# A change to a kernel

A Trainium2 kernel in Tile. Each change is traced through the code before it is run; then its result is given, and at the end why.

## The inputs

From the reference program:

~~~python
D_MODEL = 1024
BATCH = 1
SEQ = 256
DEPTH = 2
MLA_HEADS = 8
MLA_Q_RANK = 256
MLA_KV_RANK = 128
MLA_NOPE = 64
MLA_ROPE = 32
MLA_V = 64
MOBA_HEADS = 8
MOBA_HEAD_DIM = 64
MOBA_BLOCK = 256
MOBA_TOPK = 3
MOBA_Q_CHUNK = 32
RET_HEADS = 4
RET_QK_DIM = 64
RET_V_DIM = 128
RET_CHUNK = 128
RET_THETA = 10000.0
ROPE_THETA = 500000.0
PARTIAL_ROPE_DIV = 4
ATTN_Q_BLOCK = 128
D_FF = 4 * D_MODEL
NORM_EPS = 1e-6
GN_EPS = 1e-5
NEG_INF = -1e30
MOBA_W = MOBA_HEADS * MOBA_HEAD_DIM
RET_QK_W = RET_HEADS * RET_QK_DIM
RET_V_W = RET_HEADS * RET_V_DIM
MLA_OUT_W = MLA_HEADS * MLA_V
IN_SPLIT_SIZES = (MLA_Q_RANK, MLA_KV_RANK, MLA_ROPE,
                  MOBA_W, MOBA_W, MOBA_W,
                  RET_QK_W, RET_QK_W, RET_V_W, RET_V_W,
                  D_MODEL, D_MODEL, D_MODEL)
IN_COLS = sum(IN_SPLIT_SIZES)
IN_SPLIT_IDX = tuple(int(i) for i in np.cumsum(IN_SPLIT_SIZES)[:-1])
GRID_W = 64
PLE_DIM = 256
EPS = 1e-6
GLA_HEADS = 4
GLA_DK = 128
GLA_DV = 256
def setup_inputs(seed=0):
    out = dict(first_inputs(seed))
    for name, value in second_inputs(seed + 1).items():
        if name != "x":
            out[name + "_2"] = value
    return out
def setup_inputs(seed=0):
    import zlib
    import numpy as np
    out = dict(_drawn_inputs(seed))
    spreads = {}
    factors = {'mla_q_norm': 8.0,
     'mla_kv_norm': 5.047,
     'ret_gn_w': 3.911,
     'ret_gn_b': 3.734,
     'g_q_norm_2': 8.0,
     'g_k_norm_2': 8.0}
    for name, (base, spread) in spreads.items():
        noise = np.random.default_rng([zlib.crc32(name.encode()), seed]).standard_normal(out[name].shape)
        drawn = base * np.exp(spread * noise) if base else spread * noise
        out[name] = __import__('jax').numpy.asarray(drawn.astype(out[name].dtype))
    for name, factor in factors.items():
        out[name] = (out[name] * factor).astype(out[name].dtype)
    return out
~~~

## The kernel

This version passes the check below. Parts that the changes do not touch are left out, as marked.

~~~python
import math
import numpy as np
import concourse.bass as bass
import concourse.tile as tile
from concourse import mybir
F32 = mybir.dt.float32
F32R = mybir.dt.float32r
BF16 = mybir.dt.bfloat16
I32 = mybir.dt.int32
AF = mybir.ActivationFunctionType
ALU = mybir.AluOpType
AX = mybir.AxisListType
P = 128
D = 1024
NT = 2
SEQ = 256
EPS = 1e-6
RS = -0.5 * D**0.5
GN_EPS = 1e-5
NB = dict(wst=4, whi=16, wlo=16, F=10, A=8, N=6, row=3, aT=5, half=2)
NEG = -1e30
FFN = 2816
_C = {}
# ... lines 24 to 42 left out
NCONST = _off
# ... lines 44 to 46 left out
    def put(name, a):
        o, w = _C[name]
        out[:, o : o + w] = np.asarray(a, f).reshape(P, w)
# ... lines 50 to 55 left out
    def tables(dim, theta):
        e = (np.arange(0, dim, 2, dtype=f) / f(dim)).astype(f)
        inv = f(1.0) / np.power(np.float64(theta), e.astype(np.float64)).astype(f)
        ang = np.arange(SEQ, dtype=f)[:, None] * inv[None, :]
        return np.cos(ang), np.sin(ang)
    def by_token(a):
        return a.reshape(NT, P, -1).transpose(1, 0, 2)
# ... lines 63 to 82 left out
    def __new__(cls, both):
        self = super().__new__(cls, (both[:, :, 0], both[:, :, 1]))
        self.both = both
        return self
class _Chunk:
    def __init__(self, feed, key, w, K, cols, k0, per, reads):
        self.feed, self.key, self.w, self.K, self.cols, self.k0, self.per = feed, key, w, K, cols, k0, per
        self.width = sum(n for _, n in cols)
        self.ops = [None] * K
        self.left = [reads * min(per, K - u) for u in range(0, K, per)]
    def __getitem__(self, k):
        while self.ops[k] is None:
            self.feed.split_next()
        return self.ops[k]
    def read(self, k):
        u = k // self.per
        self.left[u] -= 1
        if not self.left[u]:
            self.feed.freed += 2 if self.per > 1 or self.width > 512 else 1
class _Feat:
    def __init__(self, chunk, f):
        self.chunk, self.f, self.K = chunk, f, chunk.K
    def __getitem__(self, k):
        ((h, l),) = self.chunk[k]
        return h[:, self.f : self.f + P], l[:, self.f : self.f + P]
    def read(self, k):
        self.chunk.read(k)
class _Feed:
    def __init__(self, net, specs):
        self.net = net
        self.chunks = [_Chunk(self, (w.tensor.name, w.offset, K, tuple(cols), k0), w, K, cols, k0, per, reads) for w, K, cols, k0, per, reads in specs]
        units = [(c, u) for c in self.chunks for u in range(0, c.K, c.per)]
        self.to_load, self.to_split, self.loaded = units[::-1], units[::-1], []
        self.chunks.reverse()
        self.free, self.freed, self.marks = NB["whi"], 0, []
    def take(self, key):
        c = self.chunks.pop()
        assert c.key == key, (c.key, key)
        return c
    def load_next(self):
        if self.to_load:
            c, k = self.to_load.pop()
            self.loaded.append(self.net.load(c.w, c.k0 + k, min(c.per, c.K - k), c.cols))
    def split_next(self):
        if not self.loaded:
            self.load_next()
        c, k = self.to_split.pop()
        ops = self.net.split_w(self.loaded.pop(0))
        c.ops[k : k + len(ops)] = ops
        self.free -= sum(len(o) for o in ops) if c.width > 512 else min(2, len(ops))
        while len(self.loaded) < NB["wst"] and self.to_load:
            self.load_next()
    def pump(self):
        if self.to_split and self.free >= 2:
            self.split_next()
    def step(self):
        self.free, self.freed = self.free + self.freed, 0
        self.marks = self.marks[-1:] + [self.net.traced()]
    def mark(self):
        return self.marks[0] if self.marks else self.net.traced()
class _Net:
    def __init__(self, tc, ctx, a):
        self.tc, self.nc, self.a = tc, tc.nc, a
        self.marks = []
        pool = lambda name, **kw: ctx.enter_context(tc.tile_pool(name=name, bufs=1, **kw))
        self.cp = pool("const")
        self.wp = pool("weights")
        self.ap = pool("acts")
        self.sp = pool("small")
# ... lines 152 to 157 left out
        self.q = self.nc.sync
    def nm(self, s):
        self.n += 1
        return f"{self.part}_{s}_{self.n}"
    def page(self, shape, dt=F32, name="pg"):
        tag = name if name in NB else self.stream
        return self.ap.tile(shape, dt, tag=tag, name=self.nm(name), bufs=NB[tag])
    def small(self, shape, name="sm"):
        return self.sp.tile(shape, F32, tag="sm" + self.stream, name=self.nm(name), bufs=16)
    def acc(self, name="acc"):
        return self.ps.tile([P, 512], F32, tag="acc", name=self.nm(name), bufs=3)
    def psum(self, tag, shape=(P, 512)):
        return self.ps.tile(list(shape), F32, tag=tag, name=self.nm(tag), bufs={"s": 2, "tr": 2, "o": 1}[tag])
    def load(self, w, k0, nk, cols):
        w3 = w.rearrange("(k p) n -> p k n", p=P)
        st = self.wp.tile([P, nk, sum(n for _, n in cols)], F32, tag="wst", name=self.nm("wst"), bufs=NB["wst"])
        o = 0
        for c0, n in cols:
            self.nc.sync.dma_start(st[:, :, o : o + n], w3[:, k0 : k0 + nk, c0 : c0 + n])
            o += n
        return st
    @property
    def stream(self):
        return self._stream
    @stream.setter
    def stream(self, s):
        self._stream = s
        self.marks.append((len(self.tc.nc.cur_bb.bb.instructions), s))
    def traced(self):
        return len(self.tc.nc.cur_bb.bb.instructions)
    def behind(self, ins, end):
        traced = self.tc.nc.cur_bb.bb.instructions
        for start, stream in reversed(self.marks):
            if stream in "NF" and start < end:
                for i in reversed(traced[start:end]):
                    if i.engine == ins.ins.engine:
                        dep = mybir.DependencyInfo(mybir.DependencyClass.NoSync, mybir.DependencyReason.DATA)
                        self.tc.add_manual_dep(ins.ins, i.name, dep, reason="weights")
                        return
            end = min(end, start)
# ... lines 198 to 200 left out
        nk, width = st.shape[1:]
# ... lines 202 to 216 left out
    def chunk(self, w, K, cols, k0=0):
        return self.feed.take((w.tensor.name, w.offset, K, tuple(cols), k0))
    def mm(self, ps, lhs, ws, start=True, stop=True, piece=0, mid={}):
        nc = self.nc
        self.feed.step()
        n = len(lhs)
        for k in range(n):
# ... lines 224 to 231 left out
            if k % 2 or n == 1:
                self.feed.pump()
    def chunk_w(self, w, K, c0, width=256, k0=0):
        c = self.chunk(w, K, [(c0, width)], k0)
        return [_Feat(c, f) for f in range(0, width, P)]
    def mm_w(self, ps, ws, xw):
        nc = self.nc
        self.feed.step()
        n = ws.K
        for k in range(n):
            nc.tensor.matmul(ps, ws[k][0], xw[k], start=k == 0, stop=False)
        for k in range(n):
            nc.tensor.matmul(ps[:, :SEQ], ws[k][1], xw[k][:, :SEQ], start=False, stop=k == n - 1)
            ws.read(k)
            if k % 2:
                self.feed.pump()
    def sum_w(self, y, ps, scale=1.0):
        s = self.page([P, SEQ], name="half")
        self.nc.scalar.activation(s, ps[:, SEQ:], AF.Copy, scale=scale)
        if scale == 1.0:
            self.nc.vector.tensor_tensor(y, ps[:, :SEQ], s, op=ALU.add)
        else:
            self.nc.vector.scalar_tensor_tensor(y, ps[:, :SEQ], scale, s, op0=ALU.mult, op1=ALU.add)
    @staticmethod
    def kw(hl):
        return [x.both[:, j].rearrange("p u t i -> p (u t i)") for x in hl for j in range(x.both.shape[1])]
    def split_T(self, src, hl, t, scale=1.0):
        nc = self.nc
        o = 0
        for hi, lo in hl:
            m = hi.shape[1]
            tr = self.psum("tr")
            for j in range(m):
                nc.tensor.transpose(tr[:, j * P : (j + 1) * P], src[:, o + j * P : o + (j + 1) * P], self.ident)
            o += m * P
            x = tr[:, : m * P].rearrange("p (k i) -> p k i", k=m)
            nc.scalar.activation(hi[:, :, t], x, AF.Copy, scale=scale)
            if scale == 1.0:
                nc.vector.tensor_tensor(lo[:, :, t], x, hi[:, :, t].bitcast(F32), op=ALU.subtract)
            else:
                nc.vector.scalar_tensor_tensor(lo[:, :, t], x, scale, hi[:, :, t].bitcast(F32), op0=ALU.mult, op1=ALU.subtract)
    def aT(self, nk=8):
        res = []
        for k in range(0, nk, 4):
            m = min(4, nk - k)
            x = self.ap.tile([P, m, 2, NT, P], F32R, tag="aT", name=self.nm("aT"), bufs=NB["aT"])
            res.append(_Parts(x))
        return res
    @staticmethod
    def ks(hl, t):
        return [(hi[:, j, t], lo[:, j, t]) for hi, lo in hl for j in range(hi.shape[1])]
    def copy(self, out, in_, eng=None, scale=1.0):
        if eng is None:
            self.flip ^= 1
            eng = "v" if self.flip else "s"
        if eng == "v":
            self.nc.vector.tensor_copy(out, in_)
        else:
            self.nc.scalar.activation(out, in_, AF.Copy, scale=scale)
    def rsqrt(self, m, n):
        nc = self.nc
        r0 = self.small([P, n])
        nc.gpsimd.tensor_tensor(r0, m, self.mhalf[:, :n], op=ALU.pow)
        b = self.small([P, n])
        if n == 1:
            nc.vector.scalar_tensor_tensor(b, r0, m, r0, op0=ALU.mult, op1=ALU.mult)
        else:
            nc.vector.tensor_tensor(b, r0, r0, op=ALU.mult)
            nc.vector.tensor_tensor(b, b, m, op=ALU.mult)
        r = self.small([P, n])
        nc.vector.scalar_tensor_tensor(r, b, -3.0, r0, op0=ALU.add, op1=ALU.mult)
        return r
    def mean_eps(self, ss, width, m2=None):
        n = ss.shape[-1]
        m = self.small([P, n])
        e = EPS
        if m2 is not None:
            e = self.small([P, 1])
            self.nc.gpsimd.tensor_scalar(e, m2, EPS, None, op0=ALU.mult)
        self.nc.gpsimd.tensor_scalar(m, ss, 1.0 / width, e, op0=ALU.mult, op1=ALU.add)
        return m
    def square(self, x, acc):
        n = x.shape[-1]
        j = self.ap.tile([P, 512], BF16, tag="junk", name=self.nm("junk"), bufs=1)
        return self.nc.scalar.activation(j[:, :n], x, AF.Square, accum_out=acc)
    def sumsq(self, halves, eps=EPS):
        ss = self.row_sums(halves)
        m = self.small([P, 1])
        self.nc.vector.tensor_scalar(m, ss[:, 0:1], ss[:, 1:2], D * eps, op0=ALU.add, op1=ALU.add)
        return m
    def rstd(self, halves, eps=EPS):
        return self.rsqrt(self.sumsq(halves, eps), 1)
    def fetch(self, out, in_, queued=True):
        n = self.traced()
        ins = self.q.dma_start(out, in_)
        if queued:
            self.behind(ins, n)
    def bcast(self, ap2, row, width, queued=True):
        g = self.ap.tile([P, width], F32, tag="g", name=self.nm("g"), bufs=2) if width == D else self.page([P, width], name="row")
        self.fetch(g, bass.AP(tensor=ap2.tensor, offset=ap2.offset + row * width, ap=[[0, P], [1, width]]), queued)
        return g
    def halves(self, x):
        return [x[:, :512], x[:, 512:]]
    def norm_of(self, ap2, row):
        nc = self.nc
        g = self.bcast(ap2, row, D)
        hl = self.aT()
        def fill(t):
            x = self.X[t]
            r = self.rstd(self.halves(x))
            for n in range(2):
                y = self.page([P, 512])
                s = slice(n * 512, n * 512 + 512)
                nc.vector.scalar_tensor_tensor(y, x[:, s], r, g[:, s], op0=ALU.mult, op1=ALU.mult)
                self.split_T(y, hl[n : n + 1], t, RS)
        return hl, fill
    def gain_of(self, ap2, row, queue=None):
        nc = self.nc
        g = self.sp.tile([P, 8], F32, tag="gT", name=self.nm("gT"), bufs=2)
        (queue or nc.scalar).dma_start(g, bass.AP(tensor=ap2.tensor, offset=ap2.offset + row * D, ap=[[1, P], [P, 8]]))
        hl = self.aT()
        def fill(t, halves=None):
            for n, x in enumerate(halves or self.halves(self.X[t])):
                hi, lo = hl[n]
                tr = self.psum("tr")
                for j in range(4):
                    nc.tensor.transpose(tr[:, j * P : (j + 1) * P], x[:, j * P : (j + 1) * P], self.ident)
                for j in range(4):
                    y, gj = tr[:, j * P : (j + 1) * P], g[:, n * 4 + j : n * 4 + j + 1]
                    nc.scalar.activation(hi[:, j, t], y, AF.Copy, scale=gj)
                    nc.vector.scalar_tensor_tensor(lo[:, j, t], y, gj, hi[:, j, t].bitcast(F32), op0=ALU.mult, op1=ALU.subtract)
        return hl, fill
    def row_sums(self, halves, late=False):
        ss = self.small([P, 2])
        for i, x in enumerate(halves):
            ins = self.square(x, ss[:, i : i + 1])
            if late:
                self.tc.keep_in_program_order(ins)
        return ss
    def row_factors(self, t, z=None, late=False):
        p = self.nc.gpsimd
        x = self.sp.tile([P, 4], F32, tag="rows", name=self.nm("rows"), bufs=4)
        m, one = x[:, 0:1], None
        ss = self.row_sums(self.halves(self.X[t]), late)
        p.tensor_tensor(m, ss[:, 0:1], ss[:, 1:2], op=ALU.add)
        p.tensor_scalar(m, m, 1.0 / D, EPS, op0=ALU.mult, op1=ALU.add)
        if z:
            one = self.power(m, -0.5)
            e = self.small([P, 1])
            p.tensor_scalar(e, m, EPS, None, op0=ALU.mult)
            sz = self.row_sums(z)
            p.tensor_tensor(m, sz[:, 0:1], sz[:, 1:2], op=ALU.add)
            p.tensor_scalar(m, m, 1.0 / D, e, op0=ALU.mult, op1=ALU.add)
        q = self.power(m, 1.0)
        for i, f in ((1, -0.5), (2, -0.25), (3, 0.125)):
            p.tensor_scalar(x[:, i : i + 1], q, f, None, op0=ALU.mult)
        return [x[:, i : i + 1] for i in range(4)] + [one]
    def power(self, m, f):
        p = self.nc.gpsimd
        r0, b = self.small([P, 1]), self.small([P, 1])
        p.tensor_tensor(r0, m, self.mhalf[:, :1], op=ALU.pow)
        p.tensor_tensor(b, r0, r0, op=ALU.mult)
        p.tensor_tensor(b, b, m, op=ALU.mult)
        p.tensor_scalar(b, b, -3.0, f, op0=ALU.add, op1=ALU.mult)
        p.tensor_tensor(b, b, r0, op=ALU.mult)
        return b
    def steps(self, part, stream, gen):
        def run():
            was = self.part, self.stream
            self.part, self.stream = part, stream
            next(gen, None)
            self.part, self.stream = was
        return run
    def later(self, f, *args):
        def g():
            yield f(*args)
        return self.steps(self.part, self.stream, g())
# ... lines 409 to 421 left out
    def scaled(self, x, c, s, r):
        for i, y in enumerate((c, s)):
            self.nc.gpsimd.tensor_scalar(x[:, i], y, r, None, op0=ALU.mult)
        return x[:, 0], x[:, 1]
# ... lines 426 to 465 left out
    def branch_ks(self, outs):
        hl = self.aT(4)
        for t in range(NT):
            self.split_T(outs[t], hl, t)
        return [self.ks(hl, t) for t in range(NT)]
    def gated(self, w_gate, g0, xk, w_b, ok, merged, first, last=None, step=lambda: None, step2=lambda: None, half=(0.5, 0.5)):
        nc = self.nc
        late = lambda: None
        for n in range(2):
# ... lines 475 to 484 left out
            for t in range(NT):
# ... lines 486 to 491 left out
                if first:
                    m = self.page([P, 512])
                    merged.append(m)
                    nc.vector.scalar_tensor_tensor(m, th, 1.0, pb, op0=ALU.add, op1=ALU.mult)
                else:
                    m = merged[n * NT + t]
                    nc.vector.scalar_tensor_tensor(th, th, 1.0, pb, op0=ALU.add, op1=ALU.mult)
                    nc.vector.tensor_tensor(m, m, th, op=ALU.add)
                if last is not None:
                    late = self.later(self.split_T, m, last[n : n + 1], t, 0.5)
        return late
    def split(self, x, hi, lo, scale=1.0):
        nc = self.nc
        x4 = x.rearrange("p (k t i) -> p k t i", t=NT, i=P)
        nc.scalar.activation(hi, x4, AF.Copy, scale=scale)
        if scale == 1.0:
            nc.vector.tensor_tensor(lo, x4, hi.bitcast(F32), op=ALU.subtract)
        else:
            nc.vector.scalar_tensor_tensor(lo, x4, scale, hi.bitcast(F32), op0=ALU.mult, op1=ALU.subtract)
    def setup(self, consts):
        nc = self.nc
        self.mhalf = self.cp.tile([P, 16], F32, name="mhalf")
        nc.gpsimd.memset(self.mhalf, -0.5)
        self.X = [self.cp.tile([P, D], F32, name=f"X{t}") for t in range(NT)]
        self.load_x(0)
        self.ident = self.cp.tile([P, P], F32, name="ident")
        self.consts = consts
        self.cst = {}
    def warm_up(self):
        self.zeros = self.page([P, 512], BF16, name="row")
        self.nc.vector.memset(self.zeros, 0.0)
        j = self.small([P, 1])
        self.nc.scalar.activation(j, self.zeros[:, :1], AF.Square)
        self.nc.scalar.dma_start(self.ident, self.consts[:, :P])
    def idle(self, n):
        ps = self.psum("o")
        for i in range(n):
            self.tc.keep_in_program_order(self.nc.tensor.matmul(ps, self.zeros[:, :P], self.zeros, start=True, stop=True))
    def load_x(self, t):
        for h in range(2):
            s = slice(h * 512, h * 512 + 512)
            self.nc.sync.dma_start(self.X[t][:, s], self.a["x"][0, t * P : (t + 1) * P, s])
    def load_tables(self):
        o0, o1 = _C["neg"][0], _C["decay"][0]
        c = self.cp.tile([P, o1 - o0], F32, name="consts")
        self.nc.sync.dma_start(c, self.consts[:, o0:o1])
        self.cst = {n: c[:, o - o0 : o - o0 + w] for n, (o, w) in _C.items() if o0 <= o < o1}
    def tables(self):
        nc = self.nc
        self.ident_b = self.cp.tile([P, P], BF16, name="ident_b")
        self.tc.keep_in_program_order(nc.vector.tensor_copy(self.ident_b, self.ident))
        self.neg_b = self.cp.tile([P, P], BF16, name="neg_b")
        self.tc.keep_in_program_order(nc.vector.tensor_copy(self.neg_b, self.cst["neg"]))
    def block_consts(self, block, first, last):
        if block == self.block:
            return
        self.block = block
        o0, o1 = _C[first][0], _C[last][0] + _C[last][1]
        c = self.cp.tile([P, o1 - o0], F32, tag="blk", name=self.nm("blk"), bufs=1)
        self.fetch(c, self.consts[:, o0:o1])
        self.cst.update({n: c[:, o - o0 : o - o0 + w] for n, (o, w) in _C.items() if o0 <= o < o1})
    def tab(self, name, t):
        c = self.cst[name]
        w = c.shape[-1] // 2
        return c[:, t * w : (t + 1) * w]
# ... lines 557 to 581 left out
    def weights2(self, l):
# ... lines 583 to 588 left out
        for hp in range(2):
# ... lines 590 to 600 left out
        NC = FFN // 256
# ... lines 602 to 614 left out
    def layer1(self, l, hl, after, second=lambda: None):
# ... lines 616 to 626 left out
        def factors():
            if not l:
                self.rows = [self.row_factors(t, late=True) for t in range(NT)]
            for t in range(NT):
                rr.append(self.rows[t][1])
                half.append(self.rows[t][2])
        if l:
            factors()
        rt = [self.ap.tile([P, 512], F32, tag="axial", name=self.nm("rt"), bufs=2) for t in range(NT)]
        def tab(name, t):
            o, n = {"mla": (0, 32), "moba": (64, 16), "ret": (128, 64)}[name]
            x = rt[t][:, o : o + 2 * n].rearrange("p (i d) -> p i d", i=2)
            return self.scaled(x, self.tab(name + "_c", t), self.tab(name + "_s", t), rr[t])
# ... lines 640 to 642 left out
        def latent(t):
            ps = self.acc()
            self.mm(ps[:, :416], xk[t], w, mid={} if l or t else {3: second, 7: factors})
            ss = self.small([P, 2])
            self.square(ps[:, :256], ss[:, 0:1])
            self.square(ps[:, 256:384], ss[:, 1:2])
            e = self.small([P, 1])
            nc.gpsimd.tensor_scalar(e, self.rows[t][0], EPS, None, op0=ALU.mult)
            m = self.small([P, 2])
            nc.gpsimd.tensor_scalar(m[:, 0:1], ss[:, 0:1], 1.0 / 256, e, op0=ALU.mult, op1=ALU.add)
            nc.gpsimd.tensor_scalar(m[:, 1:2], ss[:, 1:2], 1.0 / 128, e, op0=ALU.mult, op1=ALU.add)
            f = self.rsqrt(m, 2)
            y = self.page([P, 384])
            nc.vector.scalar_tensor_tensor(y[:, :256], ps[:, :256], f[:, 0:1], gq[:, :256], op0=ALU.mult, op1=ALU.mult)
            nc.vector.scalar_tensor_tensor(y[:, 256:], ps[:, 256:384], f[:, 1:2], gq[:, 256:384], op0=ALU.mult, op1=ALU.mult)
            kp = self.ap.tile([P, 32], F32, tag="kpe", name=self.nm("kpe"), bufs=2)
            self.rope(kp[:, None, :], ps[:, None, 384:416], tab("mla", t), 1, 32)
            kpe.append(kp)
            def turn():
                hl = [(self.page([P, 3, 1, P], F32R), self.page([P, 3, 1, P], F32R))]
                self.split_T(y, hl, 0, -0.5)
                lat[t] += self.ks(hl, 0)
            lates.append(self.later(turn))
        def moba_in(i, t, w):
            ps = self.acc()
            self.mm(ps, xk[t], w)
            pg = self.page([P, 8, 64])
            p3 = ps.rearrange("p (h d) -> p h d", h=8)
            if i < 2:
                self.copy(pg[:, :, 16:], p3[:, :, 16:], "s", rr[t])
                self.rope(pg[:, :, :16], p3[:, :, :16], mtab[t], 8, 16)
            else:
                self.copy(pg, p3, "s", rr[t])
            mo[i].append(pg)
# ... lines 677 to 717 left out
        def heads_T(src):
            out = []
            for quad in src:
                tr = self.psum("tr")
                for j in range(4):
                    nc.tensor.transpose(tr[:96, j * P : (j + 1) * P], quad[:, j], self.ident)
                T = self.page([96, 4, P])
                self.copy(T.rearrange("p a b -> p (a b)"), tr[:96])
                out.append(T)
            return out
# ... lines 728 to 766 left out
        def parity_T(src):
            tr = self.psum("tr")
            n = src.shape[-1] // P
            for j in range(n):
                nc.tensor.transpose(tr[:, j * P : (j + 1) * P], src[:, j * P : (j + 1) * P], self.ident)
            return tr
        def padded(tr, c0, n):
            E = self.page([P, n, P])
            O = self.page([P, n, P])
            nc.gpsimd.memset(E[64:], 0.0)
            nc.gpsimd.memset(O[:64], 0.0)
            self.copy(E[:64].rearrange("p a b -> p (a b)"), tr[:64, c0 : c0 + n * P], "s")
            self.copy(O[64:].rearrange("p a b -> p (a b)"), tr[64:, c0 : c0 + n * P], "v")
            return E, O
        mqT, mkT = [], []
        for t in range(NT):
            tr = parity_T(mo[0][t].rearrange("p h d -> p (h d)"))
            T = self.page([P, 4, P])
# ... lines 785 to 795 left out
        def retention(hl):
            rqT, rkT = [], []
            for t in range(NT):
                tr = parity_T(rqk[t])
                T = self.page([P, 2, P])
# ... lines 801 to 816 left out
            for t in range(NT):
                o = self.psum("o")
                for h in range(4):
                    sl = slice(h * P, (h + 1) * P)
                    if t == 0:
                        nc.tensor.matmul(o[:, sl], sT[h][:, :P], rv[0][:, sl], start=True, stop=True)
                    else:
                        nc.tensor.matmul(o[:, sl], sT[h][:, P : 2 * P], rv[0][:, sl], start=True, stop=False)
                        nc.tensor.matmul(o[:, sl], sT[h][:, 2 * P :], rv[1][:, sl], start=False, stop=True)
                mv = self.small([P, 4, 2])
                for h in range(4):
                    st = self.small([P, 6])
                    nc.vector.bn_stats(st, o[:, h * P : (h + 1) * P])
                    nc.vector.bn_aggr(mv[:, h], st)
                m = self.small([P, 4])
                nc.gpsimd.tensor_scalar(m, mv[:, :, 1], GN_EPS, None, op0=ALU.add)
                r = self.rsqrt(m, 4)
                y = self.page([P, 512])
                for h in range(4):
                    sl = slice(h * P, (h + 1) * P)
                    nc.vector.tensor_scalar(y[:, sl], o[:, sl], mv[:, h, 0:1], r[:, h : h + 1], op0=ALU.subtract, op1=ALU.mult)
                nc.vector.tensor_tensor(y, y, gnw, op=ALU.mult)
                nc.vector.scalar_tensor_tensor(y, y, -0.5, gnb, op0=ALU.mult, op1=ALU.add)
                nc.vector.scalar_tensor_tensor(y, y, half[t], sgr[t], op0=ALU.mult, op1=ALU.mult)
                outs.append(y)
                yield
            for t in range(NT):
                self.split_T(outs[t], hl, t)
                yield
        hl = self.aT(4)
# ... lines 847 to 853 left out
        hl = self.aT()
        late = self.gated(w_in, 5536, xk, a["w_branch_ret"][l], o_ret, merged, False, hl, half=half)
        self.part, self.stream = "out1", "N"
        mk = [self.ks(hl, t) for t in range(NT)]
        hl, fill = self.gain_of(a["mlp_norm"], l)
# ... lines 859 to 879 left out
        NC = 8
        def relu2(ps):
            y = self.page([P, 512])
            nc.scalar.activation(y, ps, AF.Relu)
            nc.vector.scalar_tensor_tensor(y, ps, 0.0, y, op0=ALU.max, op1=ALU.mult)
            return y
# ... lines 886 to 913 left out
        def down(cs, hls, done=None):
            ws = [self.chunk(w_dn, 4, [(0, 1024)], k0=c * 4) for c in cs]
            for t in range(NT):
                for n in range(2):
                    for c, hl, w in zip(cs, hls, ws):
                        self.mm(dn[t][n], self.ks(hl, t), w, start=c == 0, stop=c == NC - 1, piece=n)
                if done:
                    done(t)
        def done(t):
            for n in range(2):
                s = slice(n * 512, n * 512 + 512)
                nc.vector.scalar_tensor_tensor(self.X[t][:, s], dn[t][n], r2[t], self.X[t][:, s], op0=ALU.mult, op1=ALU.add)
            after(t)
# ... lines 927 to 932 left out
        down([NC - 2, NC - 1], [hls[NC - 2], hls[NC - 1]], done)
    def add_normed(self, t, halves, g, eps=EPS):
        nc = self.nc
        r = self.rstd(halves, eps=eps)
        ys = []
        for n in range(2):
            y = self.page([P, 512])
            nc.vector.scalar_tensor_tensor(y, halves[n], RS, g[:, n * 512 : n * 512 + 512], op0=ALU.mult, op1=ALU.mult)
            ys.append(y)
        for n in range(2):
            s = slice(n * 512, n * 512 + 512)
            nc.vector.scalar_tensor_tensor(self.X[t][:, s], ys[n], r, self.X[t][:, s], op0=ALU.mult, op1=ALU.add)
    def layer2(self, l, hl, after, second=lambda: None):
# ... lines 946 to 961 left out
        raT = self.ap.tile([P, SEQ], F32, tag="raT", name=self.nm("raT"), bufs=1)
# ... lines 963 to 967 left out
        gv = [[], []]
        second()
        ws = [self.chunk(w_in, 8, [(1024 + n * 512, 512)]) for n in range(2)]
        rows = self.rows
        half = [r[2] for r in rows]
        for t, n in ((0, 0), (0, 1), (1, 0), (1, 1)):
            if (t, n) == (1, 1):
# ... lines 975 to 977 left out
                one = self.ap.tile([P, P], F32, tag="neg", name=self.nm("one"), bufs=1)
                nc.gpsimd.memset(one, 1.0)
                rowf = self.ap.tile([P, 512], F32, tag="axial", name=self.nm("rowf"), bufs=2)
# ... lines 981 to 996 left out
        pair = lambda: self.ap.tile([P, 2, 2, 512], F32, tag="aT", name=self.nm("la"), bufs=NB["aT"])
        la, es = ([x[:, d] for d in range(2)] for x in (pair(), pair()))
        for hp in range(2):
# ... lines 1000 to 1008 left out
        one = self.small([P, 1])
# ... lines 1010 to 1014 left out
        sS = [[None] * 2 for _ in range(2)]
        sX = [[None] * 2 for _ in range(2)]
        self.part, self.stream = "glain", "F"
        qks = [[], []]
        for hp in range(2):
# ... lines 1020 to 1030 left out
        for hp in range(2):
# ... lines 1032 to 1099 left out
            self.copy(z.rearrange("p a b c -> p (a b c)"), s, "s")
            sX[1][hp], sX[0][hp] = z[:, 0], z[:, 1]
        self.part, self.stream = "gg", "F"
        sg = [[], []]
        for n in range(2):
            w = self.chunk(w_in, 8, [(2048 + n * 512, 512)])
            for t in range(NT):
# ... lines 1107 to 1109 left out
                nc.scalar.activation(pg, ps, AF.Tanh, scale=half[t])
                nc.vector.scalar_tensor_tensor(pg, pg, 1.0, ps, op0=ALU.add, op1=ALU.mult)
                p3 = pg.rearrange("p (h d) -> p h d", h=2)
                nc.vector.scalar_tensor_tensor(p3, p3, rows[t][3], ggla[:, None, :].to_broadcast([P, 2, 256]), op0=ALU.mult, op1=ALU.mult)
                sg[t].append(pg)
        def gla_out(hl):
            for t in range(NT):
                for hp in range(2):
                    o = self.psum("o")
                    for j in range(2):
                        sl = slice(j * 256, j * 256 + 256)
                        nc.tensor.matmul(o[:, sl], sS[t][hp][:, j], gv[t][hp][:, sl], start=True, stop=False)
                        nc.tensor.matmul(o[:, sl], sX[t][hp][:, j], gv[1 - t][hp][:, sl], start=False, stop=True)
                    ss = self.small([P, 2])
                    for j in range(2):
                        self.square(o[:, j * 256 : j * 256 + 256], ss[:, j : j + 1])
                    r = self.rsqrt(self.mean_eps(ss, 256), 2)
                    y = self.page([P, 512])
                    for j in range(2):
                        sl = slice(j * 256, j * 256 + 256)
                        nc.vector.scalar_tensor_tensor(y[:, sl], o[:, sl], r[:, j : j + 1], sg[t][hp][:, sl], op0=ALU.mult, op1=ALU.mult)
                    yield
                    self.split_T(y, hl[hp : hp + 1], t)
        hl = self.aT()
        oT = [self.ks(hl, t) for t in range(NT)]
        outs = self.steps("glaout", "A", gla_out(hl))
        outs()
        self.part, self.stream = "gqain", "F"
        tabs = []
        ct, st = (self.cst[n].rearrange("p (t a d) -> p t a d", t=2, a=2) for n in ("ax_c", "ax_s"))
        for i in range(2):
# ... lines 1141 to 1143 left out
            neg = self.ap.tile([P, 128], F32, tag="neg", name=self.nm("neg"), bufs=1)
            nc.vector.tensor_scalar(neg, gn, -1.0, None, op0=ALU.mult)
            CS = self.ap.tile([P, 2, 2, 128], F32, tag="axial", name=self.nm("axial"), bufs=2)
            C, S = CS[:, 0], CS[:, 1]
# ... lines 1148 to 1153 left out
        def axial(x, heads, t, tab):
            C, S = tab
            y = self.page([P, heads, 128])
            nc.vector.tensor_tensor(y, x, C[:, t][:, None, :].to_broadcast([P, heads, 128]), op=ALU.mult)
            b = self.page([P, heads, 128])
            x4 = x.rearrange("p h (a u d) -> p h a u d", a=2, u=2)
            b4 = b.rearrange("p h (a u d) -> p h a u d", a=2, u=2)
            S4 = S[:, t].rearrange("p (a u d) -> p a u d", a=2, u=2)
            for u in range(2):
                nc.vector.tensor_tensor(b4[:, :, :, u], x4[:, :, :, 1 - u], S4[:, None, :, u].to_broadcast([P, heads, 2, 32]), op=ALU.mult)
            nc.vector.tensor_tensor(y, y, b, op=ALU.add)
            return y
        w = self.chunk(w_in, 8, [(4128, 512)])
        akT = [self.page([P, 2, NT, 1, P], F32R) for i in range(2)]
        lates = [lambda: None] * 2
        late = lambda: lates.pop(0)()
        av = []
        for t in range(NT):
            ps = self.acc()
            self.mm(ps, xk[t], w)
            late()
            outs()
            ss = self.small([P, 2])
            for j in range(2):
                self.square(ps[:, j * P : (j + 1) * P], ss[:, j : j + 1])
            rk = self.rsqrt(self.mean_eps(ss, 128, rows[t][0]), 2)
            kn = self.page([P, 2, P])
            for j in range(2):
                nc.scalar.activation(kn[:, j], ps[:, j * P : (j + 1) * P], AF.Copy, scale=rk[:, j : j + 1])
            v = self.page([P, 2, 256], F32R)
            nc.scalar.activation(v[:, 0], ps[:, 256:], AF.Copy, scale=rows[t][1])
            nc.vector.scalar_tensor_tensor(v[:, 1], ps[:, 256:], rows[t][1], v[:, 0].bitcast(F32), op0=ALU.mult, op1=ALU.subtract)
            av.append(v)
            turn = lambda y, hi, lo: self.split_T(y, [(hi, lo)], 0)
            lates.append(self.later(turn, axial(kn, 2, t, tabs[1]).rearrange("p h d -> p (h d)"), *(x[:, :, t] for x in akT)))
        qT, rq = [[], []], [[], []]
        def attend(hl):
            its = [(n, t, hp) for n in range(2) for t in range(NT) for hp in range(2)]
            ps_, pt_ = {}, {}
            for i in range(len(its) + 2):
                if i >= 2:
                    n, t, hp = its[i - 2]
                    ph, pl = pt_.pop(i - 2)
                    if hp == 0:
                        o = self.psum("o")
# ... lines 1199 to 1248 left out
        for n in range(2):
            w = self.chunk(w_in, 8, [(3104 + n * 512, 512)])
            for t in range(NT):
                ps = self.acc()
                self.mm(ps, xk[t], w)
                late()
                (attn if n and t else outs)()
                ss = self.small([P, 4])
                for j in range(4):
                    self.square(ps[:, j * P : (j + 1) * P], ss[:, j : j + 1])
                sc = self.small([P, 4])
                nc.gpsimd.tensor_scalar(sc, self.rsqrt(self.mean_eps(ss, 128, rows[t][0]), 4), -0.5 * 128**-0.5, None, op0=ALU.mult)
                rq[n].append(sc)
                y = axial(ps.rearrange("p (h d) -> p h d", h=4), 4, t, tabs[0])
                T = [(self.page([P, 4, 1, P], F32R), self.page([P, 4, 1, P], F32R))]
                lates.append(self.later(self.split_T, y.rearrange("p h d -> p (h d)"), T, 0))
                qT[n].append(self.ks(T, 0))
        self.part, self.stream = "gatea", "N"
        def step():
            if lates:
                late()
            attn()
        merged = []
        self.gated(w_in, 4640, xk, a["w_o_gla_2"][l], oT, merged, True, step=step, step2=attn, half=half)
        aT = [self.ks(ahl, t) for t in range(NT)]
        self.part, self.stream = "gateb", "N"
        hl = self.aT()
        late = self.gated(w_in, 5664, xk, a["w_o_attn_2"][l], aT, merged, False, hl, step=attn, half=half)
        self.part, self.stream = "out2", "N"
        mk = [self.ks(hl, t) for t in range(NT)]
# ... lines 1279 to 1284 left out
        hl, fill = self.norm_of(a["g_ffn_pre_2"], l)
# ... lines 1286 to 1306 left out
        NC = FFN // 256
        def swiglu(y, gate, up):
            nc.scalar.activation(y, gate, AF.Tanh, scale=0.5)
            nc.vector.scalar_tensor_tensor(y, y, 1.0, gate, op0=ALU.add, op1=ALU.mult)
            nc.vector.scalar_tensor_tensor(y, y, 0.5, up, op0=ALU.mult, op1=ALU.mult)
# ... lines 1312 to 1341 left out
        def down(cs, hls, done=None):
            ws = [self.chunk(w_dn, 2, [(0, 1024)], k0=c * 2) for c in cs]
            for t in range(NT):
                for n in range(2):
                    for c, hl, w in zip(cs, hls, ws):
                        self.mm(dn[t][n], self.ks(hl, t), w, start=c == 0, stop=c == NC - 1, piece=n)
                if done:
                    done(t)
# ... lines 1350 to 1359 left out
        def project():
            for n in range(2):
                w = self.chunk(a["w_ple_proj_2"][l], 2, [(n * 512, 512)])
                for t in range(NT):
                    ps = self.psum("s")
                    self.mm(ps, pk[t], w)
                    e = self.page([P, 512], name="F")
                    self.copy(e, ps, "s")
                    emb[t].append(e)
        def done(t):
            if t == 1:
                project()
            self.add_normed(t, dn[t], g)
            self.split_T(self.X[t], hx, t)
# ... lines 1374 to 1388 left out
def net(tc, out, consts, blocks="1122", **a):
    from contextlib import ExitStack
    with ExitStack() as ctx:
# ... lines 1392 to 1396 left out
        hl, fill = n.gain_of(pre[blocks[0]], 0)
# ... lines 1398 to 1413 left out
        def second():
            fill(1)
        for i, b in enumerate(blocks):
# ... lines 1417 to 1419 left out
            def after(t):
                halves = n.halves(n.X[t])
                if not nxt:
                    for h in range(2):
                        s = slice(h * 512, h * 512 + 512)
                        tc.nc.sync.dma_start(out[0, t * P : (t + 1) * P, s], halves[h])
                    return
                if t == 0:
                    made["next"] = n.gain_of(pre[nxt], seen[nxt])
                z = None
                if norm is not None:
                    z = [n.page([P, 512]) for h in range(2)]
                    for h in range(2):
                        tc.nc.vector.tensor_tensor(z[h], halves[h], norm[:, h * 512 : h * 512 + 512], op=ALU.mult)
                made["next"][1](t, z)
                r = n.row_factors(t, z)
                made["rows"].append(r)
                for h in range(2 if z else 0):
                    tc.nc.scalar.activation(halves[h], z[h], AF.Copy, scale=r[4])
            l = seen[b]
            seen[b] += 1
            (n.layer1 if b == "1" else n.layer2)(l, hl, after, *([second] if i == 0 else []))
            if nxt:
                hl = made["next"][0]
                n.rows = made["rows"]
_INS = [
    "x", "attn_norm", "w_in", "mla_q_norm", "mla_kv_norm", "mla_w_q_up", "mla_w_kv_up", "ret_gn_w", "ret_gn_b",
# ... lines 1447 to 1451 left out
def kernel(**inputs):
    import concourse.bacc as bacc
    from concourse.bass_utils import run_bass_kernel_spmd
    nc = bacc.Bacc("TRN2", target_bir_lowering=False, num_devices=1)
    arrays, args = {}, {}
    for name in _INS:
        v = np.ascontiguousarray(inputs[name])
        arrays[f"in_{name}_dram"] = v
        args[name] = nc.dram_tensor(f"in_{name}_dram", v.shape, mybir.dt.from_np(v.dtype), kind="ExternalInput").ap()
    arrays["in_consts_dram"] = _constants()
    consts = nc.dram_tensor("in_consts_dram", (P, NCONST), F32, kind="ExternalInput").ap()
    out = nc.dram_tensor("out_0_dram", (1, SEQ, D), F32, kind="ExternalOutput").ap()
# ... lines 1464 to 1468 left out
~~~

## The check

Each version is built for the chip and then run in the instruction-level simulator with its race detector on. The run must end, and the outputs must be finite and agree with the reference within bounds. A version can fail by a data race, a semaphore race, a deadlock, NaN or inf, wrong values, a read of memory that it has not written, or a refusal by the build. The simulator fills memory that was never written with NaN and refuses most reads of bytes that still belong to an earlier tile. Tile gives a tile its slot at its first write; tiles of one tag take their slots in the order in which the code first writes them, while other ready work may be reordered; a deadlock over slots is found when the kernel is built. The race detector takes semaphore waits and drains, with what follows from them, as order. Queue order serves between TensorE's matmuls and transposes, except in the row-tile case below; on another engine it does not order a compute instruction's write after an earlier compute instruction's read, whatever the distance. It also counts as data races, when nothing orders them, two engines on one PSUM bank and 32-partition quadrant, reads included; two matmuls from different row tiles of one tiling mode into one bank and quadrant; and two Pool instructions in which different Q7 cores both read or both write the same 16 partitions, the cores being counted from each operand's start partition. A wait on an engine's compute instruction covers its earlier compute instructions. Most reads of SBUF or PSUM bytes last written under another tensor's name are refused, padding included.

## Change 1, to the kernel above

~~~diff
--- before.py
+++ after.py
@@ -289,26 +289,26 @@
         else:
             self.nc.scalar.activation(out, in_, AF.Copy, scale=scale)
     def rsqrt(self, m, n):
-        nc = self.nc
-        r0 = self.small([P, n])
-        nc.gpsimd.tensor_tensor(r0, m, self.mhalf[:, :n], op=ALU.pow)
-        b = self.small([P, n])
-        if n == 1:
-            nc.vector.scalar_tensor_tensor(b, r0, m, r0, op0=ALU.mult, op1=ALU.mult)
-        else:
-            nc.vector.tensor_tensor(b, r0, r0, op=ALU.mult)
-            nc.vector.tensor_tensor(b, b, m, op=ALU.mult)
-        r = self.small([P, n])
-        nc.vector.scalar_tensor_tensor(r, b, -3.0, r0, op0=ALU.add, op1=ALU.mult)
+        v = self.nc.vector
+        r, h, q = (self.small([P, n]) for _ in range(3))
+        v.tensor_scalar(r.bitcast(I32), m.bitcast(I32), 1, None, op0=ALU.arith_shift_right)
+        v.tensor_scalar(r.bitcast(I32), r.bitcast(I32), -1.0, float(0x5F3759DF), op0=ALU.mult, op1=ALU.add)
+        def mrr():
+            if n == 1:
+                v.scalar_tensor_tensor(h, r, m, r, op0=ALU.mult, op1=ALU.mult)
+            else:
+                v.tensor_tensor(h, r, r, op=ALU.mult)
+                v.tensor_tensor(h, h, m, op=ALU.mult)
+        mrr()
+        v.tensor_scalar(q, h, 0.375, -1.25, op0=ALU.mult, op1=ALU.add)
+        v.tensor_tensor(q, q, h, op=ALU.mult)
+        v.scalar_tensor_tensor(r, q, 1.875, r, op0=ALU.add, op1=ALU.mult)
+        mrr()
+        v.scalar_tensor_tensor(r, h, -3.0, r, op0=ALU.add, op1=ALU.mult)
         return r
-    def mean_eps(self, ss, width, m2=None):
-        n = ss.shape[-1]
-        m = self.small([P, n])
-        e = EPS
-        if m2 is not None:
-            e = self.small([P, 1])
-            self.nc.gpsimd.tensor_scalar(e, m2, EPS, None, op0=ALU.mult)
-        self.nc.gpsimd.tensor_scalar(m, ss, 1.0 / width, e, op0=ALU.mult, op1=ALU.add)
+    def mean_eps(self, ss, width, e=EPS):
+        m = self.small([P, ss.shape[-1]])
+        self.nc.vector.tensor_scalar(m, ss, 1.0 / width, e, op0=ALU.mult, op1=ALU.add)
         return m
     def square(self, x, acc):
         n = x.shape[-1]
@@ -369,32 +369,24 @@
                 self.tc.keep_in_program_order(ins)
         return ss
     def row_factors(self, t, z=None, late=False):
-        p = self.nc.gpsimd
-        x = self.sp.tile([P, 4], F32, tag="rows", name=self.nm("rows"), bufs=4)
+        v, p = self.nc.vector, self.nc.gpsimd
+        x = self.sp.tile([P, 5], F32, tag="rows", name=self.nm("rows"), bufs=4)
         m, one = x[:, 0:1], None
-        ss = self.row_sums(self.halves(self.X[t]), late)
-        p.tensor_tensor(m, ss[:, 0:1], ss[:, 1:2], op=ALU.add)
-        p.tensor_scalar(m, m, 1.0 / D, EPS, op0=ALU.mult, op1=ALU.add)
+        def mean(ss, e):
+            v.tensor_scalar(m, ss[:, 0:1], ss[:, 1:2], 1.0 / D, op0=ALU.add, op1=ALU.mult)
+            v.tensor_scalar(m, m, e, None, op0=ALU.add)
+        mean(self.row_sums(self.halves(self.X[t]), late), EPS)
         if z:
-            one = self.power(m, -0.5)
-            e = self.small([P, 1])
-            p.tensor_scalar(e, m, EPS, None, op0=ALU.mult)
-            sz = self.row_sums(z)
-            p.tensor_tensor(m, sz[:, 0:1], sz[:, 1:2], op=ALU.add)
-            p.tensor_scalar(m, m, 1.0 / D, e, op0=ALU.mult, op1=ALU.add)
-        q = self.power(m, 1.0)
-        for i, f in ((1, -0.5), (2, -0.25), (3, 0.125)):
-            p.tensor_scalar(x[:, i : i + 1], q, f, None, op0=ALU.mult)
-        return [x[:, i : i + 1] for i in range(4)] + [one]
-    def power(self, m, f):
-        p = self.nc.gpsimd
-        r0, b = self.small([P, 1]), self.small([P, 1])
-        p.tensor_tensor(r0, m, self.mhalf[:, :1], op=ALU.pow)
-        p.tensor_tensor(b, r0, r0, op=ALU.mult)
-        p.tensor_tensor(b, b, m, op=ALU.mult)
-        p.tensor_scalar(b, b, -3.0, f, op0=ALU.add, op1=ALU.mult)
-        p.tensor_tensor(b, b, r0, op=ALU.mult)
-        return b
+            one, e = self.small([P, 1]), self.small([P, 1])
+            v.tensor_scalar(e, m, EPS, None, op0=ALU.mult)
+            v.tensor_scalar(one, self.rsqrt(m, 1), RS, None, op0=ALU.mult)
+            mean(self.row_sums(z), e)
+        q = self.rsqrt(m, 1)
+        v.tensor_scalar(x[:, 1:2], q, RS, None, op0=ALU.mult)
+        p.tensor_scalar(x[:, 2:3], q, -0.25, None, op0=ALU.mult)
+        p.tensor_scalar(x[:, 3:4], q, 0.125, None, op0=ALU.mult)
+        p.tensor_scalar(x[:, 4:5], m, EPS, None, op0=ALU.mult)
+        return [x[:, i : i + 1] for i in range(5)] + [one]
     def steps(self, part, stream, gen):
         def run():
             was = self.part, self.stream
@@ -510,8 +502,6 @@
             nc.vector.scalar_tensor_tensor(lo, x4, scale, hi.bitcast(F32), op0=ALU.mult, op1=ALU.subtract)
     def setup(self, consts):
         nc = self.nc
-        self.mhalf = self.cp.tile([P, 16], F32, name="mhalf")
-        nc.gpsimd.memset(self.mhalf, -0.5)
         self.X = [self.cp.tile([P, D], F32, name=f"X{t}") for t in range(NT)]
         self.load_x(0)
         self.ident = self.cp.tile([P, P], F32, name="ident")
@@ -646,11 +636,10 @@
             ss = self.small([P, 2])
             self.square(ps[:, :256], ss[:, 0:1])
             self.square(ps[:, 256:384], ss[:, 1:2])
-            e = self.small([P, 1])
-            nc.gpsimd.tensor_scalar(e, self.rows[t][0], EPS, None, op0=ALU.mult)
+            e = self.rows[t][4]
             m = self.small([P, 2])
-            nc.gpsimd.tensor_scalar(m[:, 0:1], ss[:, 0:1], 1.0 / 256, e, op0=ALU.mult, op1=ALU.add)
-            nc.gpsimd.tensor_scalar(m[:, 1:2], ss[:, 1:2], 1.0 / 128, e, op0=ALU.mult, op1=ALU.add)
+            nc.vector.tensor_scalar(m[:, 0:1], ss[:, 0:1], 1.0 / 256, e, op0=ALU.mult, op1=ALU.add)
+            nc.vector.tensor_scalar(m[:, 1:2], ss[:, 1:2], 1.0 / 128, e, op0=ALU.mult, op1=ALU.add)
             f = self.rsqrt(m, 2)
             y = self.page([P, 384])
             nc.vector.scalar_tensor_tensor(y[:, :256], ps[:, :256], f[:, 0:1], gq[:, :256], op0=ALU.mult, op1=ALU.mult)
@@ -829,7 +818,7 @@
                     nc.vector.bn_stats(st, o[:, h * P : (h + 1) * P])
                     nc.vector.bn_aggr(mv[:, h], st)
                 m = self.small([P, 4])
-                nc.gpsimd.tensor_scalar(m, mv[:, :, 1], GN_EPS, None, op0=ALU.add)
+                nc.vector.tensor_scalar(m, mv[:, :, 1], GN_EPS, None, op0=ALU.add)
                 r = self.rsqrt(m, 4)
                 y = self.page([P, 512])
                 for h in range(4):
@@ -1113,23 +1102,29 @@
                 nc.vector.scalar_tensor_tensor(p3, p3, rows[t][3], ggla[:, None, :].to_broadcast([P, 2, 256]), op0=ALU.mult, op1=ALU.mult)
                 sg[t].append(pg)
         def gla_out(hl):
-            for t in range(NT):
-                for hp in range(2):
-                    o = self.psum("o")
-                    for j in range(2):
-                        sl = slice(j * 256, j * 256 + 256)
-                        nc.tensor.matmul(o[:, sl], sS[t][hp][:, j], gv[t][hp][:, sl], start=True, stop=False)
-                        nc.tensor.matmul(o[:, sl], sX[t][hp][:, j], gv[1 - t][hp][:, sl], start=False, stop=True)
-                    ss = self.small([P, 2])
-                    for j in range(2):
-                        self.square(o[:, j * 256 : j * 256 + 256], ss[:, j : j + 1])
-                    r = self.rsqrt(self.mean_eps(ss, 256), 2)
-                    y = self.page([P, 512])
-                    for j in range(2):
-                        sl = slice(j * 256, j * 256 + 256)
-                        nc.vector.scalar_tensor_tensor(y[:, sl], o[:, sl], r[:, j : j + 1], sg[t][hp][:, sl], op0=ALU.mult, op1=ALU.mult)
-                    yield
-                    self.split_T(y, hl[hp : hp + 1], t)
+            turns = []
+            for i in range(2 * NT):
+                t, hp = divmod(i, 2)
+                if i >= 2:
+                    turns.pop(0)()
+                o = self.psum("os"[i % 2])
+                for j in range(2):
+                    sl = slice(j * 256, j * 256 + 256)
+                    nc.tensor.matmul(o[:, sl], sS[t][hp][:, j], gv[t][hp][:, sl], start=True, stop=False)
+                    nc.tensor.matmul(o[:, sl], sX[t][hp][:, j], gv[1 - t][hp][:, sl], start=False, stop=True)
+                ss = self.small([P, 2])
+                for j in range(2):
+                    self.square(o[:, j * 256 : j * 256 + 256], ss[:, j : j + 1])
+                r = self.rsqrt(self.mean_eps(ss, 256), 2)
+                y = self.page([P, 512])
+                for j in range(2):
+                    sl = slice(j * 256, j * 256 + 256)
+                    nc.vector.scalar_tensor_tensor(y[:, sl], o[:, sl], r[:, j : j + 1], sg[t][hp][:, sl], op0=ALU.mult, op1=ALU.mult)
+                turns.append(self.later(self.split_T, y, hl[hp : hp + 1], t))
+                yield
+            for turn in turns:
+                turn()
+                yield
         hl = self.aT()
         oT = [self.ks(hl, t) for t in range(NT)]
         outs = self.steps("glaout", "A", gla_out(hl))
@@ -1176,7 +1171,7 @@
             ss = self.small([P, 2])
             for j in range(2):
                 self.square(ps[:, j * P : (j + 1) * P], ss[:, j : j + 1])
-            rk = self.rsqrt(self.mean_eps(ss, 128, rows[t][0]), 2)
+            rk = self.rsqrt(self.mean_eps(ss, 128, rows[t][4]), 2)
             kn = self.page([P, 2, P])
             for j in range(2):
                 nc.scalar.activation(kn[:, j], ps[:, j * P : (j + 1) * P], AF.Copy, scale=rk[:, j : j + 1])
@@ -1257,7 +1252,7 @@
                 for j in range(4):
                     self.square(ps[:, j * P : (j + 1) * P], ss[:, j : j + 1])
                 sc = self.small([P, 4])
-                nc.gpsimd.tensor_scalar(sc, self.rsqrt(self.mean_eps(ss, 128, rows[t][0]), 4), -0.5 * 128**-0.5, None, op0=ALU.mult)
+                nc.vector.tensor_scalar(sc, self.rsqrt(self.mean_eps(ss, 128, rows[t][4]), 4), -0.5 * 128**-0.5, None, op0=ALU.mult)
                 rq[n].append(sc)
                 y = axial(ps.rearrange("p (h d) -> p h d", h=4), 4, t, tabs[0])
                 T = [(self.page([P, 4, 1, P], F32R), self.page([P, 4, 1, P], F32R))]
@@ -1435,7 +1430,7 @@
                 r = n.row_factors(t, z)
                 made["rows"].append(r)
                 for h in range(2 if z else 0):
-                    tc.nc.scalar.activation(halves[h], z[h], AF.Copy, scale=r[4])
+                    tc.nc.scalar.activation(halves[h], z[h], AF.Copy, scale=r[5])
             l = seen[b]
             seen[b] += 1
             (n.layer1 if b == "1" else n.layer2)(l, hl, after, *([second] if i == 0 else []))
~~~

### Trace

1. The diff, hunk by hunk.
   - `rsqrt`: Pool `pow` is replaced by a VectorE integer seed and polynomial. It uses three `sm` tiles r, h, q of shape [P, n], with I32 bitcasts.
   - `mean_eps`: moves to VectorE; its third argument becomes the epsilon itself.
   - `row_factors`: x grows from [P, 4] to [P, 5] (tag `rows`, 4 slots), `power` is removed, and `one` moves to index 5.
   - `setup`: `mhalf` is removed.
   - `latent`: e is read from `rows[t][4]`; the two m writes go to VectorE.
   - `retention`: the GN_EPS add goes to VectorE.
   - `gla_out`: four trips, PSUM tags alternate between `o` and `s`, and the splits are delayed by two trips.
   - GQA k and q: `rows[t][4]` goes into `mean_eps`; the `sc` multiply goes to VectorE.
   - `after`: `r[4]` becomes `r[5]`.

2. `rsqrt`, arithmetic. Does the new chain return what the old one did? The old code ended with (r0·r0·m − 3)·r0, which is −2/sqrt(m). The new seed is 0x5F3759DF − (bits >> 1). The multiply and add pass through fp32, so about 32 to 64 units are lost out of some 5e8, which is negligible for a seed with a few percent error. Next q = (0.375h − 1.25)·h and r = (q + 1.875)·r, with h = m·r². This is the third-order step r·(15 − 10h + 3h²)/8: at h = 1 it gives 1·r, and an h error near 0.07 leaves roughly 1e-4. The second `mrr()` and `(h − 3)·r` give −2/sqrt(m), with an error far below that. The contract is kept: −2/sqrt(m).

3. `rsqrt`, legality and order. `arith_shift_right` stands alone in its instruction, with no second operation mixed in. All operands are SBUF and all steps are on VectorE. r is first written through `r.bitcast(I32)` and then read as F32, still the bytes of the same tile. In-place steps are elementwise at the same addresses. The Trainium skill's VectorE page says the DRAIN does not make a same-engine read-after-write safe; the code has no hand-written semaphores, and Tile places the waits for each of these tile dependencies. m is positive in each use because an epsilon is added, so the shift sees no sign bit. Nothing fails here.

4. `mean_eps` with `rows[t][4]`. Formerly e = m2·EPS was computed inside from `rows[t][0]`. Now `p.tensor_scalar(x[:, 4:5], m, EPS, None, op0=ALU.mult)` writes it, after m's last rewrite. Column 4 exists because x is [P, 5], and it is written before `latent` or the GQA loop reads it. Same value, so this closes.

5. `row_factors`, the m column. `mean` writes (ss0 + ss1)·(1/D) and then adds e. With D = 1024 this is a mean square, as before. With z, e takes m·EPS before the second `mean` overwrites m, which is the old order.

6. `row_factors`, the factors. Are the constants right for a mean? Old: `q = self.power(m, 1.0)` is (−2)·1/sqrt(m), and column 1 was −0.5·q = 1/sqrt(m). Columns 2 and 3 were 0.5/sqrt(m) and −0.25/sqrt(m).
   New: `q = self.rsqrt(m, 1)` is again −2/sqrt(m). Columns 2 and 3 keep −0.25 and 0.125, so they are unchanged. Column 1 is `v.tensor_scalar(x[:, 1:2], q, RS, None, op0=ALU.mult)`, and `RS = -0.5 * D**0.5` = −16. That makes column 1 equal 32/sqrt(m).
   RS belongs to a sum: `sumsq` adds `D * eps` and does not divide by D, so −2/sqrt(1024·mean)·(−16) = 1/sqrt(mean). Here the division by D has already been done, so column 1 is 32 times too large. For m = 1 the old column 1 is 1 and the new one is 32.

7. `one` has the same constant. Old: `self.power(m, -0.5)` = 1/sqrt(m). New: `v.tensor_scalar(one, self.rsqrt(m, 1), RS, None, op0=ALU.mult)` = 32/sqrt(m). Index 5 of the returned list is `one`, so `r[5]` picks it correctly, with a value 32 times too large.

8. Does anything absorb the factor? `rr.append(self.rows[t][1])` feeds `self.copy(pg, p3, "s", rr[t])` for the MoBA values and the non-rotary q and k. The `tab` tables carry rr too, so rotary q and k also grow by 32. MoBA logits therefore grow 1024-fold and its values 32-fold, with no normalization on the printed path. In `layer2`, `nc.scalar.activation(v[:, 0], ps[:, 256:], AF.Copy, scale=rows[t][1])` scales the attention values by 32. In `after`, `halves[h]` = z·`r[5]` makes the residual stream 32 times too large wherever a norm follows a block. No printed compensating 1/32 exists, and the constants in step 6 are on the unconditional path.

9. Finite or not? The largest risk is the MoBA softmax with logits 1024 times larger. Its lines, with `soft_causal`, are left out, so whether a row maximum is subtracted cannot be read. With a maximum subtracted, the exponentials stay at most 1 and the results are finite but wrong. The other scaled products are ordinary fp32 values far from overflow.

10. `gla_out`, count of calls. Yields: four in the loop, then one per remaining turn. Trip i = 0 leaves one turn, i = 1 two; i = 2 pops turn 0 and adds turn 2; i = 3 pops turn 1 and adds turn 3. Turns 2 and 3 remain, for calls 5 and 6. Calls to `outs()`: one at once, two in the k loop, then (0,0), (0,1), (1,0) in the q loop, six in all. So all four splits into hl are traced before `gated` reads oT.

11. `gla_out`, slots. `"os"[i % 2]` gives o, s, o, s; tag `o` has 1 slot and `s` has 2. Trip 2's `o` needs trip 0's readers (squares and the y multiplies), traced in trip 0, so no cycle forms from these lines. Two y pages of tag `A` (8 slots) are live instead of one. Whether `attend`'s hidden part matters is left open, but `attn` starts at (1,1), after call 6.

12. Removed `mhalf`: its printed readers were old `rsqrt` and `power`, both gone. In `row_factors` Pool writes columns 2 to 4 while VectorE writes column 1; bytes are disjoint, and the reads of q and m are dependencies that Tile tracks.

13. Weighing. The build and ordering lines show no fault. The factor 32 in column 1 and in `one` is certain on every schedule and reaches the outputs. Overflow to inf is a lesser possibility through the unseen softmax. The forecast is finite but wrong values.

Verdict before the run: it gives wrong values (chance of passing: 3 in 100).

### Result

The version produced NaN or inf.

~~~text
NonfiniteError: dt.float32@glaprep_pg_2469_9855_set:[[512, 128], [1, 512]]_acted has 148 nonfinite elements, 0.225830078125%
~~~

## Trying a fix

Steps 6 and 7 found it: `RS` is -16 where -0.5 belongs. The message counts 148 nonfinite of 512 × 128 = 65536 elements, 0.2258 percent, in a `glaprep` page in `layer2`, likely where an exponential takes a gate scaled through `rows` or the enlarged residual stream.

~~~diff
--- before.py
+++ after.py
@@ -380,8 +380,8 @@
             one, e = self.small([P, 1]), self.small([P, 1])
             v.tensor_scalar(e, m, EPS, None, op0=ALU.mult)
-            v.tensor_scalar(one, self.rsqrt(m, 1), RS, None, op0=ALU.mult)
+            v.tensor_scalar(one, self.rsqrt(m, 1), -0.5, None, op0=ALU.mult)
             mean(self.row_sums(z), e)
         q = self.rsqrt(m, 1)
-        v.tensor_scalar(x[:, 1:2], q, RS, None, op0=ALU.mult)
+        v.tensor_scalar(x[:, 1:2], q, -0.5, None, op0=ALU.mult)
         p.tensor_scalar(x[:, 2:3], q, -0.25, None, op0=ALU.mult)
         p.tensor_scalar(x[:, 3:4], q, 0.125, None, op0=ALU.mult)
~~~

With -0.5, column 1 and `one` are again 1/sqrt(m), the values of the old code, so the gates and the residual stream return to their former size. Tiles, counts and dependencies stay as they are, and the failing version already built. The remaining risk is a fault hidden behind the nonfinite page: the later `gla_out` order, or a small error of the new `rsqrt`. Both looked sound in the trace, so a pass is likely. Chance of passing: 89 in 100.

The patched version passed the check.

The pass confirms that restoring 1/sqrt(m) in column 1 and `one` cures the fault; neither line was tested alone, and the patched version was not run on a chip. Nothing of the change is given up: no wait is added, and the new `rsqrt` and `gla_out` order stay. Where the nonfinite values arose was the try's guess at left-out lines, marked "likely". `norm_of` and `add_normed` use `RS` rightly on sums; no other printed place needs mending.

## Why change 1 failed

The rule is arithmetic in the code: a constant that follows `rsqrt` has to match its argument, a sum or a mean. `RS` carries sqrt(D) for the sum that `sumsq` makes; the `mean` helper of `row_factors` has already multiplied by `1.0 / D`. Before the change, `power(m, -0.5)` and the factor -0.5 for column 1 kept `RS` away from these lines. A chip would be harmed too: the factor 32 is computed by the instructions themselves, and the wrong scales reach the outputs whether or not a nonfinite value is reported.

The trace in hindsight. Steps 6 and 7 found the fault and its constant. Step 9 went wrong: it named the MoBA softmax as the largest risk and closed with "The other scaled products are ordinary fp32 values far from overflow", without visiting GLA. The printed `la, es` pair, `ggla` and the names around `glain` point to a gated stage in `layer2`, which takes its factors from `self.rows`; no bound on its activation was established. The lines that write the `glaprep` page are left out, so the page named by the message could not be derived, but the claim of safety had no support.

Step 13 repeats the error of step 9: it allows an overflow only "through the unseen softmax" and forecasts finite values. The `gla_out` rewrite, cleared in steps 10 and 11, stands in the patched version.

To carry over. When a reciprocal square root is rerouted through a shared helper, check that the scale constant matches the argument, a sum or a mean. Before calling a wrong scale finite, look for every exponential or gate it feeds.
